# A change to a kernel

A Trainium2 kernel in raw Bass. Each change is traced through the code before it is run; then its result is given, and at the end why.

## The inputs

From the reference program:

~~~python
D_MODEL = 1024
BATCH = 1
SEQ = 256
DEPTH = 2
DEC_BATCH = 8
DEC_SEQ = 4
PAST_LEN = 2048
PAGE_SIZE = 128
MIX_WIDTH = D_MODEL
CONV_WIDTH = MIX_WIDTH // 2
CONV_K = 3
DN_HEADS = 4
DN_HEAD_DIM = (MIX_WIDTH - CONV_WIDTH) // DN_HEADS
DN_WIDTH = DN_HEADS * DN_HEAD_DIM
DN_CONV_K = 4
DN_CHUNK = 64
D_FF = 2816
N_EXPERTS = 8
TOP_K = 2
D_EXPERT = D_FF // 2
N_DENSE = (DEPTH + 1) // 2
N_MOE = DEPTH // 2
DEEPNORM_ALPHA = (2.0 * DEPTH) ** 0.25
DEEPNORM_BETA = (8.0 * DEPTH) ** -0.25
LN_EPS = 1e-5
RMS_EPS = 1e-6
OFF_CB = 0
OFF_CC = OFF_CB + CONV_WIDTH
OFF_CH = OFF_CC + CONV_WIDTH
OFF_QKV = OFF_CH + CONV_WIDTH
OFF_Z = OFF_QKV + 3 * DN_WIDTH
OFF_BETA = OFF_Z + DN_WIDTH
OFF_A = OFF_BETA + DN_HEADS
P_TOTAL = OFF_A + DN_HEADS
kernel_name = 'hymba_conv_gdn_deepnorm_adaln_step'
F32 = jnp.float32
_drawn_inputs = setup_inputs
def setup_inputs(seed: int = 0) -> dict:
    key = jax.random.key(seed)
    ks = jax.random.split(key, 32)
    nrm = jax.random.normal
    d = D_MODEL
    dt = jnp.exp(jax.random.uniform(ks[10], (DEPTH, DN_HEADS), F32, np.log(1e-3), np.log(1e-1)))
    return {
        'x_prompt': nrm(ks[0], (BATCH, SEQ, d), F32),
        'x_sample': nrm(ks[1], (DEC_BATCH, DEC_SEQ, d), F32),
        'state_conv': nrm(ks[2], (DEPTH, DEC_BATCH, CONV_K - 1, CONV_WIDTH), F32),
        'state_dn_conv': nrm(ks[3], (DEPTH, DEC_BATCH, DN_CONV_K - 1, 3 * DN_WIDTH), F32),
        'state_dn': 0.1 * nrm(ks[4], (DEPTH, DEC_BATCH, DN_HEADS, DN_HEAD_DIM, DN_HEAD_DIM), F32),
        'c_prompt': nrm(ks[5], (BATCH, d), F32),
        'c_sample': nrm(ks[6], (DEC_BATCH, d), F32),
        'w_in': nrm(ks[7], (DEPTH, d, P_TOTAL), F32) * d ** -0.5,
        'conv_w': nrm(ks[8], (DEPTH, CONV_K, CONV_WIDTH), F32) * CONV_K ** -0.5,
        'dn_conv_w': nrm(ks[9], (DEPTH, DN_CONV_K, 3 * DN_WIDTH), F32) * DN_CONV_K ** -0.5,
        'a_log': jnp.log(jax.random.uniform(ks[11], (DEPTH, DN_HEADS), F32, 1.0, 16.0)),
        'dt_bias': dt + jnp.log(-jnp.expm1(-dt)),
        'dn_norm_w': 1.0 + 0.02 * nrm(ks[12], (DEPTH, DN_HEAD_DIM), F32),
        'w_out': nrm(ks[13], (DEPTH, MIX_WIDTH, d), F32) * MIX_WIDTH ** -0.5 * DEEPNORM_BETA,
        'w_ada': nrm(ks[14], (DEPTH, d, 6 * d), F32) * d ** -0.5 * 0.2,
        'b_ada': 0.02 * nrm(ks[15], (DEPTH, 6 * d), F32),
        'ln_g': 1.0 + 0.02 * nrm(ks[16], (DEPTH, 2, d), F32),
        'ln_b': 0.02 * nrm(ks[17], (DEPTH, 2, d), F32),
        'w_ff_gate': nrm(ks[18], (N_DENSE, d, D_FF), F32) * d ** -0.5,
        'w_ff_up': nrm(ks[19], (N_DENSE, d, D_FF), F32) * d ** -0.5,
        'w_ff_down': nrm(ks[20], (N_DENSE, D_FF, d), F32) * D_FF ** -0.5 * DEEPNORM_BETA,
        'w_router': nrm(ks[21], (N_MOE, d, N_EXPERTS), F32) * d ** -0.5,
        'b_router': 0.01 * nrm(ks[22], (N_MOE, N_EXPERTS), F32),
        'w_exp_gate': nrm(ks[23], (N_MOE, N_EXPERTS, d, D_EXPERT), F32) * d ** -0.5,
        'w_exp_up': nrm(ks[24], (N_MOE, N_EXPERTS, d, D_EXPERT), F32) * d ** -0.5,
        'w_exp_down': nrm(ks[25], (N_MOE, N_EXPERTS, D_EXPERT, d), F32) * D_EXPERT ** -0.5 * DEEPNORM_BETA,
    }
def setup_inputs(seed=0):
    import zlib
    import numpy as np
    out = dict(_drawn_inputs(seed))
    spreads = {}
    factors = {'dn_norm_w': 7.359, 'b_router': 4.078}
    for name, (base, spread) in spreads.items():
        noise = np.random.default_rng([zlib.crc32(name.encode()), seed]).standard_normal(out[name].shape)
        drawn = base * np.exp(spread * noise) if base else spread * noise
        out[name] = jnp.asarray(drawn.astype(out[name].dtype))
    for name, factor in factors.items():
        out[name] = (out[name] * factor).astype(out[name].dtype)
    return out
~~~

## The kernel

This version passes the check below. Parts that the changes do not touch are left out, as marked.

~~~python
from contextlib import ExitStack
import concourse.bass as bass
from concourse import mybir
F32 = mybir.dt.float32
F32R = mybir.dt.float32r
ALU = mybir.AluOpType
ACT = mybir.ActivationFunctionType
AX_X = mybir.AxisListType.X
P = 128
D = 1024
KT = D // P
NP_ = 256
# ... lines 13 to 48 left out
GRP = {'A': (2, 3, [0, 1, 2, 3]), 'B': (6, 7, [4, 5, 6, 7])}
# ... lines 50 to 64 left out
for _r in range(DENSE, NE):
    SLOT_OFF[_r] = sum(w_ for _, _, w_ in SLOTS)
# ... lines 67 to 78 left out
NSLOT = sum(w_ for _, _, w_ in SLOTS)
# ... lines 80 to 119 left out
XG = x_blocks()
# ... lines 121 to 131 left out
def steps_of():
# ... lines 133 to 137 left out
    def more_ada(n=1):
        for _ in range(n):
# ... lines 140 to 151 left out
    for l in range(DEPTH):
# ... lines 153 to 160 left out
        fill = [(m, t) for m in range(6, 14) for t in range(2)]
        def filler(n=1):
            for _ in range(n):
# ... lines 164 to 168 left out
        def solve(k, lev):
            s.append((k, l, lev, 'A'))
# ... lines 171 to 434 left out
def diagonal(grp):
    return [(GRP[grp][y], slice(32 * g, 32 * g + 32)) for y, g in enumerate((0, 1) if grp == 'A' else (2, 3))]
# ... lines 437 to 445 left out
def program(nc, ins, outs, steps=None):
    steps = STEPS if steps is None else steps
    with ExitStack() as ctx:
# ... lines 449 to 451 left out
        def S(name):
            if name not in sems:
                sems[name] = ctx.enter_context(nc.semaphore(name))
            return sems[name]
        bank = [ctx.enter_context(nc.psum_tensor(f"bank{i}", [P, 512], F32)) for i in range(8)]
# ... lines 457 to 473 left out
        ident = sb("ident", [P, P])
        ones = sb("ones", [P, P])
# ... lines 476 to 499 left out
        base = nc.sbuf_base
        base = (base + 63) // 64 * 64
# ... lines 502 to 570 left out
        X = nc.alloc_sbuf_tensor_at("X", [P, NU, P], F32, offset=hi_at)
# ... lines 572 to 696 left out
        def _(sp):
# ... lines 698 to 818 left out
        def _(pool):
# ... lines 820 to 829 left out
            then(pool.memset(ones[:, :], 1.0))
            then(pool.memset(cT[:, :, :], 0.0))
            then(pool.memset(ident[:, :], 0.0))
            keep(ident[:, :], [[-1, P]], 0, 1, ALU.not_equal, 1.0)
# ... lines 834 to 891 left out
        def _(pe):
            def fill(base, b, nth=1):
                if base[b] + nth - 1 > 0:
                    pe.wait_ge(read[b], base[b] + nth - 1)
# ... lines 896 to 907 left out
            def x_tiles(b, t, g, xh, xl, start=True, stop=True):
                _, _, kk, w_ = XG[g]
# ... lines 910 to 915 left out
            def slot_tiles(out, g, xh, xl, start, stop):
                _, _, kk, w_ = XG[g]
                wh = hi_x[g % XSPLIT][:, 0:kk * w_].rearrange("p (k n) -> p k n", k=kk)
                wl = lo_x[g % XRAW][:, 0:kk * w_].rearrange("p (k n) -> p k n", k=kk)
                for k in range(kk):
                    pe.matmul(out, xh[:, k, :], wh[:, k, :], start=start and k == 0, stop=False)
                    pe.matmul(out, xh[:, k, :], wl[:, k, :], start=False, stop=False)
                    mm = pe.matmul(out, xl[:, k, :], wh[:, k, :], start=False, stop=stop and k == kk - 1)
                return mm
            def rest_block(g):
                r, b, kk, w_ = XG[g]
                rs = r - DENSE
                i = TILES[r][1]
                n_ = SLOTS[i][2]
                pe.wait_ge(S(f"x_full{g % XRAW}"), 16 * (g // XRAW + 1))
                if g == REST[0]:
                    pe.wait_ge(S("gb_made"), DENSE)
                    pe.wait_ge(S("x_up_read"), DENSE * XCB)
                if b < SUP:
                    ci, up, half = b // 4, b // 2 % 2, b % 2
                    x_, to = UG[:, 4 * half:4 * half + 4, SLOTS[i][1]:SLOTS[i][1] + n_], 2 * up + 1
                    first, last = half == 0, half == 1
                    if first and up:
                        pe.wait_ge(S("rest_hf_made"), 3 * rs + ci)
                    elif first:
                        pe.wait_ge(S("rest_sg_made"), 3 * rs + ci)
                        if ci == 0:
                            pe.wait_ge(S("slot_hl_made"), 3 * rs)
                            pe.wait_ge(S("rest_hx_made"), 3 * rs)
                else:
                    h, q = DOWN[b - SUP]
                    x_, to = HRX[:, 4 * q:4 * q + kk, P:P + n_], (5 if h else 7)
                    first, last = q == 0, q == 2
                    pe.wait_ge(S("rest_hx_made"), 3 * rs + q + 1)
                    if first and h == 0:
                        pe.wait_ge(S("y_scaled"), DENSE * XDB)
                        pe.wait_ge(S("sc_read"), 4 * rs)
                    elif first:
                        pe.wait_ge(S("slot_hl_made"), 3 * rs + 2)
                w = x_raw(g).rearrange("p (k n) -> p k n", k=kk)
                for k in range(kk):
                    for q, (c0, c1) in enumerate(columns(i, w_)):
                        mm = pe.matmul(bank[to][n_ * q:n_ * q + n_, 0:c1 - c0], x_[:, k, :], w[:, k, c0:c1],
                                       start=first and k == 0, stop=last and k == kk - 1)
                mm.then_inc(S("rest_mm"), 1)
            def rest_due(g):
                if g + REST_AHEAD in REST:
                    rest_block(g + REST_AHEAD)
            def mean_part(d):
                return pe.matmul(bank[6][:, 0:N], ones[:, :], xT[:, d, :], start=(d == 0), stop=(d == KT - 1))
            def turn_past(l, base):
                pe.wait_ge(S("past_loaded"), 32 * (l + 1))
                fill(base, 6)
                for j in range(QT):
                    pe.transpose(bank[6][:, 24 * j:24 * j + 24], SIN[0:24, j * P:j * P + P], ident[0:24, 0:24])
                for j in range(CT):
# ... lines 972 to 977 stand in the diff
                    mm = pe.matmul(bank[7][32 * (d % 4):32 * (d % 4) + 32, 0:N], wba[:, l, d, :], UM[:, d, :],
                                   start=(d < 4), stop=(d >= 4))
                return mm
            def sum_rows(src):
                for h in range(H):
                    mm = pe.matmul(bank[2][32 * h:32 * h + 32, 0:N], ones[:, 0:32], src[:, h, :], start=True, stop=True)
                return mm
            def step(s, i, base):
                n, m, a = POS[i]
                k = s[0]
                l = s[1] if len(s) > 1 else 0
                if k == 'start':
                    pe.wait_ge(S("ident_made"), 1)
                    pe.wait_ge(S("x_loaded"), 48)
                    for d in range(KT):
                        for c in range(3):
                            rows = min(P, N - c * P)
                            mm = pe.transpose(bank[d][:, c * P:c * P + rows], XIN[0:rows, c, d * P:d * P + P],
                                              ident[0:rows, 0:rows])
                        mm.then_inc(full[d], 1)
                elif k == 'params':
                    pe.wait_ge(S("p_loaded"), 160)
                    fill(base, 0)
                    for c in range(3):
                        mm = pe.transpose(bank[0][:, c * P:c * P + P], PIN[:, c, :], ident[:, :])
                    mm.then_inc(full[0], 1)
                    fill(base, 1)
                    pe.matmul(bank[1][:, 0:16], ones[0:1, :], ROW[0:1, :], start=True, stop=True).then_inc(full[1], 1)
                    fill(base, 2)
                    pe.wait_ge(S("c_silu"), 1)
                    for d in range(KT):
                        mm = pe.transpose(bank[2][:, d * 9:d * 9 + 9], CSI[:, d * P:d * P + P], ident[0:9, 0:9])
                    mm.then_inc(full[2], 1)
                elif k == 'ada':
                    if a == 0:
                        pe.wait_ge(read[2], base[2])
                    c = s[2]
                    two = paired(l, c)
                    if c % (2 if two else 4) == 0:
                        fill(base, 4)
                    for half in range(2):
                        slot = (n + half) % RAW
                        pe.wait_ge(S(f"raw_full{slot}"), 16 * ((n + half) // RAW + 1))
                        if not two:
                            d = 2 * (c % 4) + half
                            for g in range(4):
                                mm = pe.matmul(bank[4][32 * g:32 * g + 32, :], cT[:, d, :], raw[:, slot, g * 512:g * 512 + 512],
                                               start=(d == 0), stop=(d == KT - 1))
                            mm.then_inc(S("ada_used"), 1)
                        elif half == 1:
                            for d in (0, 2):
                                for x in range(2):
                                    for y in range(2):
                                        at, w_ = 32 * (2 * x + y), raw[:, (n + x) % RAW, (d + y) * 512:(d + y) * 512 + 512]
                                        mm = pe.matmul(bank[4][at:at + 32, :], cT[:, c % 2 * 4 + d + y, :], w_,
# ... lines 1033 to 1042 left out
                elif k == 'adaT':
# ... lines 1044 to 1047 left out
                    for j in range(4):
                        if paired(l, s[2]):
                            mm = pe.matmul(bank[5][:, 18 * j:18 * j + 18], adas[:, j * P:j * P + P], sel2[:, :, :], start=True, stop=True)
                        else:
                            mm = pe.transpose(bank[5][:, j * P:j * P + P], adas[:, j * P:j * P + P], ident[:, :])
# ... lines 1053 to 1081 left out
                    j = THREE.index(s[1:])
                    fill(base, t)
                    pe.wait_ge(S("tile_split"), j + 1)
                    wh = home[HOMES[j]]
                    wl = lo_x[W_SLOT['pt', *s[1:3]]][:, :].rearrange("p (k n) -> p k n", k=KT)
                    for d in range(KT):
                        if s[2:] == FIRST3 and d % 4 == 0:
                            pe.wait_ge(S("u_low_made"), 2 * l + d // 4 + 1)
                        mm = mm3(bank[t][:, 0:N], wh[:, d, :], wl[:, d, t * P:t * P + P], UH2[d // 4][:, d % 4, :], UL[:, d, :],
                                 d == 0, d == KT - 1)
                    mm.then_inc(full[t], 1)
                elif k in ('pt', 'pa'):
                    t = s[3]
                    slot = W_SLOT['pt', *s[1:3]]
                    if t == 0:
                        pe.wait_ge(S(f"raw_full{slot}"), 16 * (W_TURN[s[:3]] + 1))
                    late = ('pa', *s[1:]) in STEPS
                    if k == 'pa' or not late:
                        fill(base, t)
                    w_ = raw[:, slot, :].rearrange("p (k n) -> p k n", k=KT)
                    for d in range(KT // 2 if k == 'pt' and late else 0, KT // 2 if k == 'pa' else KT):
                        mm = pe.matmul(bank[t][:, 0:N], w_[:, d, t * P:t * P + P], UM[:, d, :], start=(d == 0), stop=(d == KT - 1))
                    if k == 'pt':
                        mm.then_inc(full[t], 1)
                elif k == 'wo':
                    t = s[3]
                    x = W_SPLIT[s[:3]]
                    if t == 0:
                        pe.wait_ge(S("lo_made"), x + 1)
                    if (s[2], t) != (0, 1):
                        fill(base, t)
                    if s[2] > 0:
                        tiles(None, t, t, x, KT, WIH, WIL).then_inc(full[t], 1)
                    elif t == 0:
                        wh = hi[half_of(x)][:, :].rearrange("p (k n) -> p k n", k=KT)
                        wl = lo[half_of(x)][:, :].rearrange("p (k n) -> p k n", k=KT)
                        for ds in [W_LOW[0:6]] + [(d,) for d in W_LOW[6:]]:
                            for y in range(2):
                                if y == 1 and ds[0] == W_LOW[0]:
                                    fill(base, 1)
                                for d in ds:
                                    if y == 0:
                                        pe.wait_ge(S("w_split"), KT * l + W_LOW.index(d) + 1)
                                    mm = mm3(bank[y][:, 0:N], wh[:, d, y * P:y * P + P], wl[:, d, y * P:y * P + P],
                                             WIH[:, d, :], WIL[:, d, :], d == W_LOW[0], d == W_LOW[-1])
                                if ds[-1] == W_LOW[-1]:
                                    mm.then_inc(full[y], 1)
                    if s[2] == 3:
                        if t == 0:
                            fill(base, 6)
                        for d in (range(4), range(4, 6))[t]:
                            mean_part(d)
                elif k == 'ss':
                    pe.wait_ge(S("squared"), 2 * H * l + H * (1 if s[2] == 'k' else 2))
# ... lines 1136 to 1141 stand in the diff
                        fill(base, b)
                        pe.matmul(bank[b][:, 0:N], ones[32 * h:32 * h + 1, :], src[32 * h:32 * h + 1, 0, :], start=True,
                                  stop=True).then_inc(full[b], 1)
                elif k == 'gc':
                    pe.wait_ge(S("g_made"), l + 1)
                    fill(base, 2)
                    g = small[:, 64:64 + NU]
                    pe.matmul(bank[2][:, 0:8], tri[:, :], g[:, 0:8], start=True, stop=True)
                    pe.matmul(bank[2][:, 8:9], tri4[:, :], g[:, 8:9], start=True, stop=True)
                    pe.matmul(bank[2][:, 16:24], ones[:, :], g[:, 0:8], start=True, stop=True)
                    pe.matmul(bank[2][:, 24:25], blk4[:, :], g[:, 8:9], start=True, stop=True).then_inc(full[2], 1)
                    for b, u0, n_ in ((3, 0, 4), (6, 4, 4), (7, 8, 1)):
                        fill(base, b)
# ... lines 1155 to 1162 stand in the diff
                elif k == 'tokk' or k == 'tokv':
                    if k == 'tokk':
                        pe.wait_ge(S("k_normed"), l + 1)
                    else:
                        pe.wait_ge(S("v8_made"), l + 1)
                    t0 = H if k == 'tokk' else 2 * H
                    for q, b in enumerate((2, 3, 6) if k == 'tokk' else (7, 2, 3)):
                        fill(base, b)
                        for x, u in enumerate([4 * q + y for y in range(4)] if q < 2 else [8]):
                            src = KV8[:, 0 if k == 'tokk' else 1, :] if u == DEC else \
                                QKV[:, t0 + u // 2, (u % 2) * P:(u % 2) * P + P]
                            mm = pe.transpose(bank[b][:, x * P:x * P + P], src, ident[:, :])
# ... lines 1175 to 1180 stand in the diff
                    for q, b in enumerate((6, 7, 2) if k == 'att' else (3, 6, 7)):
                        fill(base, b)
                        for x, u in enumerate([4 * q + y for y in range(4)] if q < 2 else [8]):
                            t0 = 0 if k == 'att' else H
                            if u == DEC:
                                wk, xq = KV8[:, 0, :], QKV[:, t0:t0 + H, NP_:N]
                            else:
                                cols = slice((u % 2) * P, (u % 2) * P + P)
                                wk, xq = QKV[:, H + u // 2, cols], QKV[:, t0 + u // 2, cols]
                            mm = pe.matmul(bank[b][:, x * P:x * P + P], wk, xq, start=True, stop=True)
                        mm.then_inc(full[b], 1)
                elif k == 'mt':
                    pe.wait_ge(S("m_made"), l + 1)
                    for q, b in enumerate((2, 3, 6)):
                        fill(base, b)
                        for x, u in enumerate([4 * q + y for y in range(4)] if q < 2 else [8]):
                            mm = pe.transpose(bank[b][:, x * P:x * P + P], M[:, u, :], ident[:, :])
                        mm.then_inc(full[b], 1)
                elif k == 'X' and s[3] == 'C':
                    fill(base, 5)
                    pe.matmul(bank[5][:, 0:P], MT[:, DEC, :], Tm[:, DEC, :], start=True, stop=True).then_inc(full[5], 1)
                elif k == 'Y' and s[3] == 'C':
                    fill(base, 5)
                    pe.matmul(bank[5][:, 0:P], X[:, DEC, :], TTm[:, DEC, :], start=True, stop=True).then_inc(full[5], 1)
# ... lines 1205 to 1210 stand in the diff
                        fill(base, GRP[s[3]][1])
                        for u in range(DEC):
                            for b, v in diagonal(s[3]):
                                mm = pe.matmul(bank[b][v, 32 * u:32 * u + 32], MT[v, u, v], Tm[v, u, v], start=True, stop=True)
                                if u == DEC - 1:
                                    mm.then_inc(full[b], 1)
                    else:
                        if s[2] == 32:
                            for b in (2, 3, 6, 7):
                                fill(base, b)
                        for x, u in enumerate(us):
                            for to, up, down in corners(s[2]):
                                mm = pe.matmul(bank[GRP[s[3]][to]][down, x * s[2]:x * s[2] + s[2]], MT[up, u, down], Tm[up, u, up],
                                               start=True, stop=True)
                                if x == len(us) - 1:
                                    mm.then_inc(full[GRP[s[3]][to]], 1)
                elif k == 'Y' and s[2] >= 32:
                    us = GRP[s[3]][2]
                    for to in ((0, 1) if s[2] == 32 else (0,)):
                        pe.wait_ge(read[GRP[s[3]][to]], base[GRP[s[3]][to]])
                    for to in ((0, 1) if s[2] == 32 else (1,)):
                        fill(base, GRP[s[3]][to])
                    for x, u in enumerate(us):
                        v = slice(x * s[2], x * s[2] + s[2])
                        for to, up, down in corners(s[2]):
                            b = GRP[s[3]][to if s[2] == 32 else 1]
                            if s[2] == 32:
                                pe.matmul(bank[b][down, v], TTm[down, u, down], X[down, u, up], start=True, stop=True)
                            mm = pe.matmul(bank[b][up, v], X[down, u, up], TTm[down, u, down], start=True, stop=True)
# ... lines 1240 to 1245 stand in the diff
                        for b, v in diagonal(s[3]):
                            pe.matmul(bank[b][v, 32 * u:32 * u + 32], TTm[v, u, v], X[v, u, v], start=True, stop=True)
                            mm = pe.matmul(bank[b][v, 32 * (DEC + u):32 * (DEC + u) + 32], X[v, u, v], TTm[v, u, v], start=True, stop=True)
                            if u == DEC - 1:
                                mm.then_inc(full[b], 1)
                elif k == 'wt':
                    for b in (3, 7):
                        pe.wait_ge(read[b], base[b])
                    fill(base, 2)
                    for h in range(H):
                        mm = pe.matmul(bank[2][:, h * P:h * P + P], R[:, h, :], TTm[:, 2 * h + 1, :], start=True, stop=True)
                    mm.then_inc(full[2], 1)
                    fill(base, 3)
                    pe.matmul(bank[3][:, 0:P], R[:, 4, :], TTm[:, DEC, :], start=True, stop=True).then_inc(full[3], 1)
                    fill(base, 6)
                    for h in range(H):
                        mm = pe.matmul(bank[6][:, h * P:h * P + P], TTm[:, 2 * h, :], VB[:, 2 * h, :], start=True, stop=True)
                    mm.then_inc(full[6], 1)
                elif k == 'c0':
                    pe.wait_ge(read[6], base[6])
                    pe.wait_ge(S("mem_loaded"), 16 * (l + 1))
                    pe.wait_ge(S("qd_made"), l + 1)
                    fill(base, 7)
                    for h in range(H):
                        mm = pe.matmul(bank[7][:, h * P:h * P + P], V[:, 2 * h, :], ATT[:, 2 * h, :], start=True, stop=True)
                    mm.then_inc(full[7], 1)
                    fill(base, 2)
                    for h in range(H):
                        mm = pe.matmul(bank[2][:, h * P:h * P + P], KD[:, 2 * h, :], V[:, 2 * h, :], start=True, stop=True)
                    mm.then_inc(full[2], 1)
                    fill(base, 3)
                    pe.wait_ge(read[3], base[3])
                    for x, m_ in enumerate((WM, QM)):
                        for q in range(NSEQ):
                            for h in range(H):
                                w_ = m_[:, h, :, :].rearrange("p q r -> p (q r)")[:, 32 * q:32 * q + 32]
                                mm = pe.matmul(bank[3][32 * h:32 * h + 32, x * P:x * P + P], w_, SD[:, q, h, :],
                                               start=(x == 0 and q == 0), stop=(x == 1 and q == NSEQ - 1))
                    mm.then_inc(full[3], 1)
                elif k == 'c1':
                    pe.wait_ge(read[2], base[2])
                    fill(base, 6)
                    for h in range(H):
                        pe.matmul(bank[6][:, h * P:h * P + P], TTm[:, 2 * h + 1, :], VB[:, 2 * h + 1, :], start=True, stop=False)
                        mm = pe.matmul(bank[6][:, h * P:h * P + P], WT[:, h, :], SP[:, h, :], start=False, stop=True)
                    mm.then_inc(full[6], 1)
                    fill(base, 3)
                    pe.matmul(bank[3][:, 0:P], TTm[:, DEC, :], VB[:, DEC, :], start=True, stop=True).then_inc(full[3], 1)
                elif k == 'c2':
                    pe.wait_ge(read[6], base[6])
                    pe.wait_ge(read[3], base[3])
                    fill(base, 7)
                    for h in range(H):
                        pe.matmul(bank[7][:, h * P:h * P + P], SP[:, h, :], QD[:, h, :], start=True, stop=False)
                        mm = pe.matmul(bank[7][:, h * P:h * P + P], V[:, 2 * h + 1, :], ATT[:, 2 * h + 1, :], start=False, stop=True)
# ... lines 1301 to 1307 left out
                    pe.matmul(bank[3][:, 0:P], WQ[:, 1, :], ident[:, :], start=False, stop=True).then_inc(full[3], 1)
# ... lines 1309 to 1313 left out
                    for h, b in enumerate((2, 3, 6, 7)):
                        pe.matmul(bank[b][:, :], KD[32 * h:32 * h + 32, DEC, :],
                                  VX[32 * h:32 * h + 32, 4 * q:4 * q + 4, :], start=True, stop=True).then_inc(full[b], 1)
                elif k == 'on':
                    pe.wait_ge(S("o_squared"), l + 1)
                    fill(base, 2)
                    sum_rows(SQO).then_inc(full[2], 1)
                elif k == 'cs_out':
                    pe.wait_ge(S("cs_taken"), l + 1)
                    fill(base, 6)
                    for j in range(CT):
                        mm = pe.transpose(bank[6][0:18, j * P:j * P + P], CSC[:, j, :], ident[:, :])
                    mm.then_inc(full[6], 1)
                elif k == 'lnm':
                    which = 2 * l + s[2]
                    if s[2] == 0:
                        pe.wait_ge(S("x_added"), which + 1)
                        parts = (6, 7)
                    elif l % 2 == 0:
                        pe.wait_ge(S("down_read0"), 3)
                        mean_part(4)
                        mean_part(5)
                        pe.wait_ge(S("x_added"), which + 1)
                        parts = (6, 7)
                    else:
                        for pair in range(4):
                            pe.wait_ge(S("sc_read"), 4 * (NE - DENSE - 1) + pair + 1)
                            if pair < 3:
                                mean_part(2 * pair)
                                mean_part(2 * pair + 1)
                        parts = (6, 7)
                    for d in parts:
                        mm = mean_part(d)
                    mm.then_inc(full[6], 1)
                elif k == 'lnv':
                    which = 2 * l + s[2]
                    fill(base, 7)
                    for d in range(KT):
                        if d % 2 == 0:
                            pe.wait_ge(S("x_squared"), QTR * which + d // 2 + 1)
                        mm = pe.matmul(bank[7][:, 0:N], ones[:, :], XSQ[:, d, :], start=(d == 0), stop=(d == KT - 1))
                    mm.then_inc(full[7], 1)
                elif k == 'ffn':
                    for b in (0, 1, 2, 3, *DOWN_BANKS[1]):
                        fill(base, b)
                    def up_block(r, b, first):
                        name, v = lo_of(m + b)
                        pe.wait_ge(S(name), r * 6 + v)
                        pair = b % 2
                        c = b // 2
                        if not (first and c == 0):
                            pe.wait_ge(S("ffn_gate_read") if pair == 0 else S("ffn_up_read"), r * 3 + c)
                        if r == 0 and b == 0 and first:
                            s_ = half_of(m)
# ... lines 1368 to 1373 stand in the diff
                                        mm = mm3(bank[t][:, 0:N], wh[:, k, t * P:t * P + P], wl[:, k, t * P:t * P + P],
                                                 UH[:, k, :], UL[:, k, :], k == 0, k == KT - 1)
                        else:
                            for t in range(2):
                                mm = tiles(None, 2 * pair + t, t, m + b, KT, UH, UL)
                        mm.then_inc(S("ffn_mm"), 1)
                    for b in range(6):
                        up_block(0, b, True)
                    for r in range(1, UP_ROUNDS):
                        for b in range(6):
                            up_block(r, b, False)
                    for b in range(6 * UP_ROUNDS, 2 * UP_CB):
                        up_block(0, b, False)
                    m2 = m + 2 * UP_CB
                    pe.wait_ge(S("ffn_gate_read"), UP_CB)
                    for r in range(0, 2):
                        for c in range(2):
                            for q in range(3):
                                b = 3 * c + q
                                name, v = lo_of(m2 + b)
                                pe.wait_ge(S(name), r * 6 + v)
                                pe.wait_ge(S("h_split"), 4 * q + DOWN_K[q] // 2)
                                if q == 0:
                                    pe.wait_ge(S(f"down_read{c}"), r + 1)
                                for t in range(2):
                                    mm = tiles(None, DOWN_BANKS[c][t], t, m2 + b, DOWN_K[q], HH[:, 8 * q:8 * q + DOWN_K[q], :],
                                               HL[:, 8 * q:8 * q + DOWN_K[q], :], start=(q == 0), stop=(q == 2))
                                mm.then_inc(S("ffn_mm"), 1)
                            if r == 1:
                                mean_part(2 * c)
                                mean_part(2 * c + 1)
                elif k == 'moe':
                    fill(base, 7)
                    pe.matmul(bank[7][0:TT, P:2 * P], ones[:, 0:TT], tri[:, :], start=True, stop=True)
                    pe.matmul(bank[7][0:TT, 2 * P:P + WMAX], ones[:, 0:TT], tri[:, 0:WMAX - P], start=True, stop=False)
                    pe.matmul(bank[7][0:TT, 2 * P:P + WMAX], ones[:, 0:TT], ones[:, 0:WMAX - P], start=False,
                              stop=True).then_inc(full[7], 1)
                    def turn_u(q, chunks=range(NTT)):
                        for c in chunks:
                            for d in (2 * q, 2 * q + 1):
                                mm = pe.transpose(bank[NTT * (q // 2) + c][0:TT, d % 4 * P:d % 4 * P + P],
                                                  U32[:, d, c * TT:c * TT + TT], ident[:, :])
# ... lines 1416 to 1424 stand in the diff
                                           start=(d < 4), stop=(d >= 4))
                        if q == QTR - 1:
                            mm.then_inc(S("logits_made"), 1)
                        if q == 0:
                            turn_u(0)
                        if q == 1:
                            pe.wait_ge(read[7], base[7] + 1)
                            for c in range(NTT):
                                pe.matmul(bank[7][0:TT, NE * c:NE * c + NE], ones[0:1, 0:TT], BR[0:1, :], start=(c == 0), stop=False)
                    turn_u(1, (0,))
                    pe.wait_ge(S("logits_copied"), 1)
                    for c in range(NTT):
                        mm = pe.matmul(bank[7][0:TT, NE * c:NE * c + NE], pb[:, c * TT:c * TT + TT], sel[:, 0:NE],
# ... lines 1438 to 1443 stand in the diff
                    for x in (2, 1, 0):
                        mm = pe.matmul(v, ones[0:TT, 0:TT], SELP[:, x:x + NTT + 1, :].rearrange("p c j -> p (c j)"),
                                       start=False, stop=(x == 0))
                    mm.then_inc(S("placed"), 1)
                    for b in (3, 4, 5):
                        fill(base, b)
                    turn_u(2)
                    turn_u(3)
# ... lines 1452 to 1457 stand in the diff
                        if v == 3:
                            pe.wait_ge(S("onehot_made"), NE - DENSE)
                        if 3 <= v < 6:
                            pe.wait_ge(S("uth_made"), v + 1)
                            pe.wait_ge(S("utl_made"), v + 1)
                        if v >= 6:
                            before = UG_ORDER[v - 6]
                            pe.wait_ge(S("ug_read_dve" if before % 2 else "ug_read_act"), before // 2 + 1)
                        for x, ut in enumerate((UTH, UTL)):
                            if v == 0 and x == 1:
                                pe.wait_ge(S("utl_made"), 3)
                            for c in range(NTT):
                                mm = pe.matmul(bank[v % 6][:, 0:c1 - c0], ut[:, c, d * P:d * P + P], OH[:, c, c0:c1],
                                               start=(x == 0 and c == 0), stop=(x == 1 and c == NTT - 1))
                        mm.then_inc(S("ug_full"), 1)
                    pe.wait_ge(S("u_split"), QTR * (l + 1))
                    pe.wait_ge(S("ug_read_act"), KT - 1)
                    pe.wait_ge(S("ug_read_dve"), KT - 1)
                    def slot_masks(i):
                        r, off, w_ = SLOTS[i]
                        if i >= 2:
                            pe.wait_ge(S("st_read"), i - 1)
                        for c in range(NTT):
                            for q in range(SPREAD[i]):
                                if SPREAD[i] == 1:
                                    pe.transpose(bank[6 + i % 2][0:w_, c * TT:c * TT + TT],
                                                 OH[:, c, off:off + w_].bitcast(F32), ident[0:TT, 0:TT])
                                else:
                                    pe.matmul(bank[6 + i % 2][w_ * q:w_ * q + w_, c * TT:c * TT + TT],
                                              OH[:, c, off:off + w_].bitcast(F32), ident[0:TT, 0:TT], start=True, stop=True)
                        for c in range(NTT):
                            for q in range(SPREAD[i]):
                                mm = pe.matmul(bank[6 + i % 2][w_ * q:w_ * q + w_, N:N + 1], OH[:, c, off:off + w_].bitcast(F32),
                                               GATR[:, c, r:r + 1], start=(c == 0), stop=(c == NTT - 1))
                        if i == len(SLOTS) - 1:
                            for c in range(NTT):
                                mm = pe.matmul(bank[6 + i % 2][0:1 + NSEQ, N + 8:N + 8 + w_], seqs[0:TT, c // 2, :],
                                               OH[:, c, off:off + w_].bitcast(F32), start=(c == 0), stop=(c == NTT - 1))
                        mm.then_inc(S("st_full"), 1)
                    for g in range(XFIRST[DENSE]):
                        r, b, kk, w_ = XG[g]
                        j = b // 2
                        if b == XUP - 2:
                            pe.wait_ge(S("x_gate_read"), r * XCB + j)
                            pe.wait_ge(S("dg_made"), 1)
                            for c in range(NTT):
                                mm = pe.matmul(bank[1][:, c * TT:c * TT + TT], ones[0:TT, :],
                                               DG[:, r, c, :], start=True, stop=True)
                            mm.then_inc(S("gb_summed"), 1)
                        rest_due(g)
                        pe.wait_ge(S("x_lo_made"), g + 1)
                        if g == 1:
                            pe.wait_ge(S("ug_read_act"), KT)
                            pe.wait_ge(S("ug_read_dve"), KT)
                        if b < XUP:
# ... lines 1513 to 1531 left out
                    def turn_h(r, ci):
# ... lines 1533 to 1545 left out
                        for f in range(CHUNK[ci]):
                            mm = pe.transpose(bank[b0 + f // 2][:, f % 2 * w_:f % 2 * w_ + w_],
                                              HFX[0:w_, 0, f * P:f * P + P], ident[0:w_, 0:w_])
                        mm.then_inc(S("ht_full"), 1)
                    def turn_rest(r, ci):
# ... lines 1551 to 1560 left out
                        for j, fs in enumerate(rest_tiles(i, ci)):
                            w_ = SLOTS[i][2] * len(fs)
                            mm = pe.transpose(bank[(0 if ci == 2 else 4) + j][:, 2 * P:2 * P + w_],
                                              HFX[0:w_, 1, j * P:j * P + P], ident[0:w_, 0:w_])
# ... lines 1565 to 1583 left out
                    def gate_rows(j):
                        pe.wait_ge(read[3], base[3] + j)
                        if j < 2:
                            for x in range(4):
                                mm = pe.transpose(bank[3][0:1 + NSEQ, x * P:x * P + P], mod[:, l, 5 * KT + 4 * j + x, :],
                                                  ident[:, :])
# ... lines 1590 to 1594 left out
                    def turn_x(c, h):
# ... lines 1596 to 1604 left out
                        for j in range(4):
                            pe.matmul(bank[Y_BANKS[c, h]][0:Y_ROWS[c], j * P:j * P + P],
                                      xT[:, 4 * h + j, c * P:c * P + Y_ROWS[c]], ident[:, :], start=(j == 0), stop=False)
# ... lines 1608 to 1665 left out
        def _(act):
# ... lines 1667 to 1698 left out
            def step(s, i, base):
# ... lines 1700 to 1929 left out
                elif k == 'moe':
                    act.wait_ge(S("logits_made"), 1)
                    act.copy(pb[:, 0:N], bank[6][:, 0:N]).then_inc(S("logits_copied"), 1)
                    def ut_hi(x):
                        act.wait_ge(S("ut_full"), x + 1)
                        v = slice(x // NTT * 512, x // NTT * 512 + 512)
                        act.copy(UTH[:, x % NTT, v], bank[x][0:TT, :]).then_inc(S("uth_made"), 1)
# ... lines 1937 to 2059 left out
        def _(dve):
# ... lines 2061 to 2108 left out
            def step(s, i, base):
# ... lines 2110 to 2345 left out
                elif k == 'tm':
                    then(dve.tensor_tensor(Tm[:, :, :], M[:, :, :], rep(lev[1][:, :], 1, NU), ALU.mult))
                    then(dve.tensor_tensor(Tm[:, :, :], rep(ident[:, :], 1, NU), Tm[:, :, :], ALU.subtract))
                    dve.wait_ge(read[6], base[6])
                    then(dve.tensor_tensor(TTm[:, :, :], MT[:, :, :], rep(lev1T[:, :], 1, NU), ALU.mult))
                    dve.tensor_tensor(TTm[:, :, :], rep(ident[:, :], 1, NU), TTm[:, :, :], ALU.subtract).then_inc(S("t_made"), 1)
# ... lines 2352 to 2359 left out
                elif k == 'X' and s[2] < 32:
# ... lines 2361 to 2364 left out
                    for b, _ in diagonal(s[3]):
                        dve.wait_ge(read[b], base[b] + 1)
                elif k == 'Y' and s[2] < 32:
# ... lines 2368 to 2372 left out
                    for b, _ in diagonal(s[3]):
                        dve.wait_ge(read[b], base[b] + 1)
                elif k == 'X':
                    b, _, us = GRP[s[3]]
                    n_ = len(us)
                    if s[2] >= 32:
# ... lines 2379 to 2383 left out
                        for to, _, _ in corners(s[2]):
                            dve.wait_ge(read[GRP[s[3]][to]], base[GRP[s[3]][to]] + 1)
                        return
                elif k == 'Y':
                    b, bt, us = GRP[s[3]]
                    n_ = len(us)
                    if s[2] >= 32:
# ... lines 2391 to 2399 left out
                        for to, _, _ in corners(s[2]):
# ... lines 2401 to 2544 left out
                elif k == 'moe':
# ... lines 2546 to 2564 left out
                    def ut_lo(x):
                        dve.wait_ge(S("uth_made"), x + 1)
                        v = slice(x // NTT * 512, x // NTT * 512 + 512)
                        dve.tensor_tensor(UTL[:, x % NTT, v], bank[x][0:TT, :], UTH[:, x % NTT, v].bitcast(F32),
                                          ALU.subtract).then_inc(S("utl_made"), 1)
# ... lines 2570 to 2599 left out
                    def gates():
# ... lines 2601 to 2607 left out
                        for c in range(NTT):
                            op = dve.tensor_tensor(DG[:, :, c, :], rep(ident[0:TT, 0:TT], 1, DENSE),
# ... lines 2610 to 2767 left out
~~~

## The check

Each version is built for the chip and then run in the instruction-level simulator with its race detector on. The run must end, and the outputs must be finite and agree with the reference within bounds. A version can fail by a data race, a semaphore race, a deadlock, NaN or inf, wrong values, a read of memory that it has not written, or a refusal by the build. The simulator fills memory that was never written with NaN and refuses most reads of bytes that still belong to an earlier tile. The race detector takes semaphore waits and drains, with what follows from them, as order. Queue order serves between TensorE's matmuls and transposes, except in the row-tile case below; on another engine it does not order a compute instruction's write after an earlier compute instruction's read, whatever the distance. It also counts as data races, when nothing orders them, two engines on one PSUM bank and 32-partition quadrant, reads included; two matmuls from different row tiles of one tiling mode into one bank and quadrant; and two Pool instructions in which different Q7 cores both read or both write the same 16 partitions, the cores being counted from each operand's start partition. A wait on an engine's compute instruction covers its earlier compute instructions. Most reads of SBUF or PSUM bytes last written under another tensor's name are refused, padding included.

## Change 1, to the kernel above

~~~diff
--- before.py
+++ after.py
@@ -972,6 +972,9 @@
                     o_ = 24 * QT + 16 * j
                     mm = pe.transpose(bank[6][:, o_:o_ + 16], SIN[0:16, (QT + j) * P:(QT + j) * P + P], ident[0:16, 0:16])
                 mm.then_inc(full[6], 1)
+            def spin(b, c, n):
+                for _ in range(n):
+                    pe.matmul(bank[b][:, c:c + P], ones[:, :], ident[:, :], start=True, stop=True)
             def ba_pair(l, q):
                 pe.wait_ge(S("u_made"), QTR * 2 * l + q + 1)
                 for d in (2 * q, 2 * q + 1):
@@ -1136,6 +1139,9 @@
                     fill(base, 2)
                     sum_rows(SQ if s[2] == 'k' else SQQ).then_inc(full[2], 1)
                 elif k == 'sp':
+                    if s[2] == 'o' and l > 0:
+                        fill(base, 2)
+                        spin(2, 0, 5)
                     pe.wait_ge(S("o_norm" if s[2] == 'o' else "norm_made"), l + 1 if s[2] == 'o' else 2 * l + 1 + (s[2] == 'q'))
                     src = RBO if s[2] == 'o' else RB
                     for h, b in enumerate((2, 3, 6, 7)):
@@ -1155,8 +1161,10 @@
                         pe.matmul(bank[b][:, 0:n_ * P], ones[:, :], GU[:, u0:u0 + n_, :], start=True, stop=True).then_inc(full[b], 1)
                 elif k == 'st_out':
                     q = s[2]
+                    fill(base, 5)
+                    if q == 0:
+                        spin(5, 0, 4)
                     pe.wait_ge(S("past_taken"), l + 1)
-                    fill(base, 5)
                     for j in range(4):
                         mm = pe.transpose(bank[5][0:27, j * P:j * P + P], CST[:, 4 * q + j, :], ident[:, :])
                     mm.then_inc(full[5], 1)
@@ -1175,6 +1183,8 @@
                         mm.then_inc(full[b], 1)
                 elif k == 'att' or k == 'kk':
                     if k == 'att':
+                        fill(base, 6)
+                        spin(6, 0, 4)
                         pe.wait_ge(S("q_normed"), l + 1)
                     else:
                         pe.wait_ge(S("k_normed"), l + 1)
@@ -1205,6 +1215,9 @@
                 elif k == 'X':
                     b, _, us = GRP[s[3]]
                     if s[2] == 2:
+                        if s[3] == 'A':
+                            fill(base, 5)
+                            spin(5, 0, 4)
                         pe.wait_ge(S("t_made"), l + 1)
                     fill(base, b)
                     if s[2] < 32:
@@ -1240,6 +1253,9 @@
                             if x == len(us) - 1:
                                 mm.then_inc(full[b], 1)
                 elif k == 'Y':
+                    if s[3] == 'A' and s[2] > 2:
+                        fill(base, 5)
+                        spin(5, 0, 3)
                     for b, _ in diagonal(s[3]):
                         fill(base, b)
                     for u in range(DEC):
@@ -1368,6 +1384,7 @@
                             wh = hi[s_][:, :].rearrange("p (k n) -> p k n", k=KT)
                             wl = lo[s_][:, :].rearrange("p (k n) -> p k n", k=KT)
                             for q in range(QTR):
+                                spin(3, 0, 17 if q == 0 else 3)
                                 pe.wait_ge(S("u_split"), QTR * l + q + 1)
                                 for t in range(2):
                                     for k in (2 * q, 2 * q + 1):
@@ -1416,9 +1433,10 @@
                             if q % 2 == 1:
                                 mm.then_inc(S("ut_full"), 1)
                     pe.wait_ge(S("router_loaded"), 32)
-                    for b in (6, 0, 1, 2):
+                    for b in (6, 0, 1, 2, 5):
                         fill(base, b)
                     for q in range(QTR):
+                        spin(5, 0, 11 if q == 0 else 3)
                         pe.wait_ge(S("u_made"), QTR * (2 * l + 1) + q + 1)
                         for d in (2 * q, 2 * q + 1):
                             mm = pe.matmul(bank[6][32 * (d % 4):32 * (d % 4) + 32, 0:N], WR[:, d, :], U32[:, d, :],
@@ -1438,6 +1456,7 @@
                                        start=False, stop=(c == NTT - 1))
                     mm.then_inc(S("logits_turned"), 1)
                     turn_u(1, (1, 2))
+                    spin(7, 3 * P, 10)
                     pe.wait_ge(S("sel_made"), 1)
                     v = bank[6][0:TT, 4 * NE:8 * NE]
                     pe.matmul(v, tri[0:TT, 0:TT], SELP[:, NTT:2 * NTT + 1, :].rearrange("p c j -> p (c j)"), start=True, stop=False)
@@ -1452,6 +1471,7 @@
                     for v, u in enumerate(UG_ORDER):
                         d, c0, c1 = u // 2, UG_CUT[u % 2], UG_CUT[u % 2 + 1]
                         if v == 0:
+                            spin(7, 3 * P, 6)
                             pe.wait_ge(S("uth_made"), 3)
                             pe.wait_ge(S("utl_made"), 1)
                             pe.wait_ge(S("onehot_made"), 2)
~~~

### Trace

1. Hunks in order.
   - `spin(b, c, n)`: n matmuls of `ones[:, :]` by `ident[:, :]` into `bank[b][:, c:c+128]`, all 128 partitions, `start=True, stop=True`, no increment.
   - `sp`, 'o', l > 0: `fill(base, 2)`, then 5 spins in bank 2 columns 0:128.
   - `st_out`: `fill(base, 5)` moved ahead of `past_taken`; for q 0, 4 spins in bank 5.
   - `att`: `fill(base, 6)`, 4 spins in bank 6.
   - `X`, level 2, group A: `fill(base, 5)`, 4 spins in bank 5.
   - `Y`, group A, level > 2 (the small-level branch): `fill(base, 5)`, 3 spins in bank 5.
   - `ffn` first block: 17, 3, 3, 3 spins in bank 3.
   - `moe` router loop: bank 5 joins the fills; 11, 3, 3, 3 spins in bank 5.
   - `moe` after `turn_u(1, (1, 2))`: 10 spins in bank 7 columns 384:512, ahead of `sel_made`.
   - `moe` at v == 0: 6 spins in bank 7 columns 384:512, ahead of `uth_made`.

2. Operands of `spin`. `ones` and `ident` are [P, P] SBUF tensors, written by Pool. The output is 128 fp32 columns in one PSUM bank, which is legal. The `start` step waits for `ident_made` before the first transpose, and `then(pool.memset(ones[:, :], 1.0))` stands before the ident writes. Every spin comes in a later step of the same queue. No printed line rewrites either tensor. The operands are sound.

3. `sp` 'o'. Does bank 2 still hold something unread? `fill` waits `read[2] >= base[2]`, the count of earlier readings of the bank. The `on` step wrote sums there with `full[2]`, and the fill covers their reading. The later loop fills bank 2 again at the same count, overwrites columns 0:N with `start=True`, and only then increments `full[2]`. A reader of the new value waits on that, and queue order puts the spins before it. A half-open 'pa' accumulation in bank 2 would be lost, but the step order is left out. Nothing printed puts one here.

4. `st_out`. The moved fill still precedes the spins, and `start=True` transposes write bank 5 afterwards. Could moving the fill ahead of `past_taken` hang? PE needed both waits before its next instruction in either order, and neither awaited event can depend on a PE instruction between them, as there was none. The spins need only the fill. No cycle is added.

5. `att`. The first of the loop's banks is 6, with the same fill. The spins land in columns 0:128 before the products overwrite them. Bank 6 also carries the `mean_part` sums, but those open in `wo` with s[2] == 3 and end at `lnm`, later in a layer than `att`. This spot holds.

6. `X` level 2 and `Y` small levels for A write bank 5 under `fill(base, 5)`. Other users of bank 5 are `adaT`, `st_out`, and the 'C' steps, each printed with its own fill and a `full[5]` increment. A spin falls between whole steps, so a finished earlier result is covered by base[5]. The next result starts afresh and its reader waits for that step's `full[5]`. The added wait could cost a cycle only if an earlier bank-5 reading needed PE work behind that wait; `base` counts earlier steps. Those consumer lines are left out, with no sign of such a need.

7. `ffn`. Bank 3 is in `for b in (0, 1, 2, 3, *DOWN_BANKS[1]): fill(base, b)`. For q = 0, 17 spins go to bank 3, then mm3 goes to banks 0 and 1 (`bank[t]`, t in 0, 1). For q = 3, 3 more spins go to bank 3. Pair 0 at b = 0 uses banks 0 and 1; bank 3 is first used by pair 1, t = 1, at b = 1, opened anew. The accumulators in banks 0 and 1 are in other zero regions, so their written bits stay.

8. `moe` router loop. Bank 5 is filled before the loop. The logits accumulate in bank 6 and the bias in bank 7. `turn_u(0)` goes to `NTT * (q // 2) + c`, banks 0 to 2 with NTT = 3. `turn_u(2)` and `turn_u(3)` go to 3 to 5 after all bank-5 spins. ACT copies bank 6 after `logits_made`; the spins do not touch bank 6. This loop is clean.

9. `moe`, the 10 spins in bank 7. What else occupies bank 7? The group
   `pe.matmul(bank[7][0:TT, NE * c:NE * c + NE], ones[0:1, 0:TT], BR[0:1, :], ...)` opens it, and
   `pe.matmul(bank[7][0:TT, NE * c:NE * c + NE], pb[...], sel[:, 0:NE], start=False, ...)` closes it for c = 0, 1, 2: columns 0:24. Then comes `mm.then_inc(S("logits_turned"), 1)`. That increment announces the turned logits, token-major, in PSUM bank 7. Their consumer must read bank 7 directly, from VectorE or ScalarE, since Pool and DMA cannot reach PSUM; the selection announced by `sel_made` derives from them.

10. Do disjoint columns rescue the spins? The ramp ends at P + WMAX, and `ones[:, 0:WMAX - P]` bounds WMAX at 256, so it ends by column 384. The spins at 384:512 overwrite no value. But the check counts two engines on one bank and 32-partition quadrant, reads included. The Trainium skill's PSUM page says a different address in the same bank and quadrant still collides. The spin output covers partitions 0 to 127, hence every quadrant of the 0:TT rows.

11. Is the consumer's read ordered against the spins? After `logits_turned` PE issues `turn_u(1, (1, 2))`, transposes into banks 1 and 2, then spins 1 to 10, and only then `pe.wait_ge(S("sel_made"), 1)`. The only wait in that stretch that could reflect the read stands after the spins. The preceding `pe.wait_ge(read[7], base[7] + 1)` at q == 1 came before the logits were even turned, so it covers only the ramp's reading. In the other direction, the reader waits for `logits_turned`, attached to the matmul before the spins; it covers earlier PE instructions and none of the later ones. Neither side orders the other. The reader's own lines are left out, but the read must follow that increment and precede `sel_made`, and that window lies open to all ten spins.

12. `moe` at v == 0: 6 more spins in bank 7 before `uth_made`. PE has passed `sel_made` by then, so the selection reads are ordered if they all precede it. Any later reading of bank 7 that nothing orders against these spins, as perhaps for gates, would be another conflict; those lines are left out. The written bits cleared in bank 7 harm nothing, as the logits group is closed and `slot_masks` overwrites later.

13. Weighing. Values stay right, since the spin columns are free and every other spin lands in a bank that is filled and then restarted. No semaphore count changes, and no added wait shows a cycle. The fault is the group of 10 spins in bank 7 between `logits_turned` and `sel_made`, against the VectorE or ScalarE reading of the logits in the same bank and quadrants. It is unordered on every schedule. The forecast is a data race reported as a PSUM bank conflict.

Verdict before the run: it fails with a data race (chance of passing: 6 in 100).

### Result

The version failed with a data race.

~~~text
PsumBankConflict: PSUM bank conflict (core 0): DVE READ(bank7) and the earlier PE WRITE(bank7) both use PSUM bank 7, partitions 0-31, and nothing orders them: the earlier instruction is PE instruction #4660 and engine DVE is only synchronized with PE instructions through #4648.
Prior Instruction I-6628 :  PE Matmult out=[dt.float32@bank7_set+384:[[512, 128], [1, 128]]] in=[dt.float32@ident_set:[[128, 128], [1, 128]], dt.float32@ones_set:[[128, 128], [1, 128]]] start_tensor_calc=True stop_tensor_calc=True tile_size=(128, 128) tile_position=(0, 0) 
Current Instruction I-14105 : DVE TensorReduce wait:S[logits_turned]>=1 out=[dt.float32@RED_171_set:[[8, 96], [1, 3]]] in=[dt.float32@bank7_set:[[512, 96], [8, 3], [1, 8]]] op=AluOpType.max axis=AxisListType.X  update:S[dve_step]++1
~~~

## Trying a fix

Steps 9 to 11 found this fault. The earlier PE WRITE at `bank7_set+384`, instruction #4660, is one of the ten spins; the DVE TensorReduce holds only `logits_turned`, which reaches #4648. Bank 5, already filled, is idle there; step 12's six spins are mended too.

~~~diff
--- before.py
+++ after.py
@@ -1457,5 +1457,5 @@
                     mm.then_inc(S("logits_turned"), 1)
                     turn_u(1, (1, 2))
-                    spin(7, 3 * P, 10)
+                    spin(5, 0, 10)
                     pe.wait_ge(S("sel_made"), 1)
                     v = bank[6][0:TT, 4 * NE:8 * NE]
@@ -1472,7 +1472,7 @@
                         d, c0, c1 = u // 2, UG_CUT[u % 2], UG_CUT[u % 2 + 1]
                         if v == 0:
-                            spin(7, 3 * P, 6)
                             pe.wait_ge(S("uth_made"), 3)
                             pe.wait_ge(S("utl_made"), 1)
+                            spin(0, 0, 6)
                             pe.wait_ge(S("onehot_made"), 2)
                         if v == 3:
~~~

Bank 5 was filled before the router loop and is next written by `turn_u(2)`, so no reader meets the ten spins. The six spins follow `uth_made` and `utl_made`, which cover both readings of bank 0, and the product for v == 0 restarts that bank. They still precede the wait for `onehot_made`. No count changes. The small risk is a left-out reader of bank 0 ordered only by `onehot_made`, or a later fault hidden so far. Chance of passing: 91 in 100.

The patched version passed the check.

The run confirms that the ten spins in bank 5 no longer meet the reader, and that the whole patched version passes; it was not run on a chip. The patch cures the fault and adds no wait. It gives up one overlap: the six spins no longer fill the wait for `uth_made` and `utl_made`, only that for `onehot_made`. That second hunk was tested by no run alone, so its need is not proven.

## Why change 1 failed

The deciding rule is that two engines on one bank and 32-partition quadrant need an order, reads included; it comes from the check and the Trainium skill's PSUM page. Before the change, no write to bank 7 was printed between the raising of `logits_turned` and the wait for `sel_made`.

A chip would be harmed if the accesses overlap in time: the page reports `PSUM_COLLISION` and mostly wrong read data.

The trace in hindsight. The forecast was right, by the right cause. Steps 9 to 11 decided it and hold. The reader's lines were left out, and the message supplied one of its reads: a DVE reduction over three groups of 8 columns.

Step 6 is false in saying of `adaT` and the 'C' steps "each printed with its own fill and a `full[5]` increment": for `adaT` neither is printed. Its closure there was a guess. Its list of the other users of bank 5 is also incomplete: in `moe`, `turn_u(2)` and `turn_u(3)`, the `bank[v % 6]` matmuls and `rest_block` write that bank too.

Step 5 is false in saying that the `mean_part` sums "open in `wo` with s[2] == 3": that is one place, and the printed code also opens them in `ffn` at `r == 1` and in `lnm` for s[2] 1 of an odd layer. Steps 3 and 5 also rested on an unprinted step order.

The passing run leaves no fault the checker sees in the spins of steps 3 to 8, which stay in place. Step 12's possible conflict is absent from the patched version, which has no spins in bank 7. Whether it was real was not run.

To carry over. When filler matmuls are added before a wait, check that every access by another engine to the same PSUM bank and 32-partition quadrant, read or write, is ordered before or after them. Free columns in that bank are not enough.
